# A change to a kernel

A Trainium2 kernel in raw Bass for eight cores. Each change is traced through the code before it is run; then its result is given, and at the end why.

## The inputs

From the reference program:

~~~python
D_MODEL = 1024
BATCH = 16
SEQ = 4096
DEPTH = 1
GRID_W = 64
CTX_LEN = 256
POOL_WIDTH = 512
POOL_WINDOWS = (2, 4, 8, 16)
POOL_GROUPS = len(POOL_WINDOWS)
POOL_GC = POOL_WIDTH // POOL_GROUPS
N_HEADS = 16
N_KV_HEADS = 4
GROUP = N_HEADS // N_KV_HEADS
HEAD_DIM = 64
ATTN_WIDTH = N_HEADS * HEAD_DIM
KV_WIDTH = N_KV_HEADS * HEAD_DIM
WINDOW = 128
Q_BLOCK = 128
ROPE_BASE = 10000.0
ROPE_AXIS_DIM = HEAD_DIM // 2
EPS = 1e-6
NEG_INF = -1e30
SPLITS = (POOL_WIDTH, POOL_WIDTH, ATTN_WIDTH, KV_WIDTH, KV_WIDTH, ATTN_WIDTH, 2 * D_MODEL)
IN_WIDTH = POOL_WIDTH * 2 + ATTN_WIDTH * 2 + KV_WIDTH * 2 + 2 * D_MODEL
K_OFF = 2 * POOL_WIDTH + ATTN_WIDTH
V_OFF = K_OFF + KV_WIDTH
kernel_name = "hybrid_pool_window_gqa_dit_block"
def setup_inputs(seed: int = 0) -> dict:
    key = jax.random.key(seed)
    ks = jax.random.split(key, 16)
    f32 = jnp.float32
    nrm = lambda k, shp, s: jax.random.normal(k, shp, f32) * s
    return {
        "x": nrm(ks[0], (BATCH, SEQ, D_MODEL), 1.0),
        "c": nrm(ks[1], (BATCH, D_MODEL), 1.0),
        "ctx": nrm(ks[2], (BATCH, CTX_LEN, D_MODEL), 1.0),
        "c_ctx": nrm(ks[3], (D_MODEL,), 1.0),
        "w_mod": nrm(ks[4], (DEPTH, D_MODEL, 3 * D_MODEL), 0.5 * D_MODEL ** -0.5),
        "b_mod": nrm(ks[5], (DEPTH, 3 * D_MODEL), 0.02),
        "norm_pre_g": 1.0 + nrm(ks[6], (DEPTH, D_MODEL), 0.05),
        "norm_post_g": 1.0 + nrm(ks[7], (DEPTH, D_MODEL), 0.05),
        "w_in": nrm(ks[8], (DEPTH, D_MODEL, IN_WIDTH), D_MODEL ** -0.5),
        "pool_w": nrm(ks[9], (DEPTH, POOL_GROUPS, POOL_GC, POOL_GC), POOL_GC ** -0.5),
        "pool_scale": 0.5 + nrm(ks[10], (DEPTH, POOL_WIDTH), 0.1),
        "sink": nrm(ks[11], (DEPTH, N_HEADS), 0.5),
        "w_branch_a": nrm(ks[12], (DEPTH, POOL_WIDTH, D_MODEL), POOL_WIDTH ** -0.5),
        "w_branch_b": nrm(ks[13], (DEPTH, ATTN_WIDTH, D_MODEL), ATTN_WIDTH ** -0.5),
        "w_out": nrm(ks[14], (DEPTH, D_MODEL, D_MODEL), D_MODEL ** -0.5),
    }
~~~

## The kernel

This version passes the check below. Parts that the changes do not touch are left out, as marked.

~~~python
import numpy as np
from contextlib import ExitStack
import concourse.bass as bass
import concourse.mybir as mybir
from concourse.ap import AP
from concourse.bass_utils import run_bass_kernel_spmd
F32 = mybir.dt.float32
BF16 = mybir.dt.bfloat16
AF = mybir.ActivationFunctionType
ALU = mybir.AluOpType
D = 1024
NCORES = 8
BPC = 2
CTX = 256
EPS = 1e-6
HP = [0, 4, 1, 5, 2, 6, 3, 7, 8, 12, 9, 13, 10, 14, 11, 15]
POOL_WINDOWS = (2, 4, 8, 16)
ENGINES = ("pe", "act", "dve", "pool", "sp")
class Buf:
    __slots__ = ("name", "last_w", "readers", "excl", "touch")
    def __init__(self, name, excl=False):
        self.name = name
        self.last_w = None
        self.readers = []
        self.touch = 0
        self.excl = excl
class Tracker:
    def __init__(self):
        self.ops = {e: [] for e in ENGINES}
        self.count = {}
        self.known = {e: {} for e in ENGINES}
        self.snap = {}
        self.opn = 0
    def _need(self, eng, ev, waits):
        if ev is None:
            return
        key, val = ev
        if eng == "pe" and key == "pe":
            return
        if self.known[eng].get(key, 0) >= val:
            return
        if val > self.count.get(key, 0):
            raise RuntimeError(f"pending event {ev} needed by {eng}")
        waits[key] = max(waits.get(key, 0), val)
    def _apply_waits(self, eng, waits):
        kn = self.known[eng]
        for key, val in waits.items():
            if kn.get(key, 0) < val:
                kn[key] = val
            sn = self.snap.get((key, val))
            if sn:
                for k2, v2 in sn.items():
                    if kn.get(k2, 0) < v2:
                        kn[k2] = v2
    def emit(self, eng, fn, reads=(), writes=(), inc=True, dma_sem=None):
        waits = {}
        self.opn += 1
# ... lines 58 to 86 left out
        for b in writes:
            b.last_w = ev
            b.readers = []
        self.ops[eng].append((sorted(waits.items()), fn, incspec))
        return ev
    def barrier(self):
        allv = dict(self.count)
        for eng in ENGINES:
            waits = {}
            for key, val in allv.items():
                if val > 0 and self.known[eng].get(key, 0) < val:
                    if eng == "pe" and key == "pe":
                        continue
                    waits[key] = val
            self._apply_waits(eng, waits)
            if waits:
                self.ops[eng].append((sorted(waits.items()), None, None))
    def final_wait(self, eng, keys):
        waits = {k: self.count[k] for k in keys if self.count.get(k, 0) > 0}
        self._apply_waits(eng, waits)
        self.ops[eng].append((sorted(waits.items()), None, None))
    def replay_engine(self, eng, eobj, sems):
        for waits, fn, incspec in self.ops[eng]:
            for key, val in waits:
                eobj.wait_ge(sems[key], val)
            if fn is None:
                continue
            ins = fn(eobj)
            if incspec is not None:
                ins.then_inc(sems[incspec[0]], incspec[1])
# ... lines 117 to 146 left out
def build_program(L, STOP=0):
    NT = L // 128
    nc = bass.Bass("TRN2", target_bir_lowering=False)
    def din(name, shape):
        return nc.dram_tensor(name, list(shape), F32, kind="ExternalInput").ap()
# ... lines 152 to 169 left out
    y_d = nc.dram_tensor("y", [BPC, L, D], F32, kind="ExternalOutput").ap()
    ggs_d = nc.dram_tensor("gg_scr", [BPC, D], F32, kind="ExternalOutput").ap()
    tr = Tracker()
    E = tr.emit
    es = ExitStack()
    semkeys = list(ENGINES)
    def pstep(t):
        return t[:].ap[0][0]
    def view(t, off, dims):
        a = t[:]
        return AP(a.tensor, a.offset + off, [[a.ap[0][0], 128]] + [list(d) for d in dims])
    def pview(t, p0, pn, off, dims):
        a = t[p0:p0 + pn]
        return AP(a.tensor, a.offset + off, [[a.ap[0][0], pn]] + [list(d) for d in dims])
    with es:
        def sb(name, shape, dt, stack=es):
            return stack.enter_context(nc.sbuf_tensor("s_" + name, list(shape), dt))
        Wtok = sb("Wtok", [128, 8, 3072], BF16)
        Wfeat = sb("Wfeat", [128, 8, 2560], BF16)
        Wa = sb("Wa", [128, 4, D], BF16)
        Wb = sb("Wb", [128, 8, D], BF16)
        Wo = sb("Wo", [128, 8, D], BF16)
        Wp = sb("Wp", [128, 4, 128], BF16)
        ident = sb("ident", [128, 128], BF16)
        band = sb("band", [128, 640], BF16)
        mh = sb("mh", [128, 1], F32)
        gs = sb("gs", [128, 32], F32)
        sh = sb("sh", [128, 32], F32)
        gg = sb("gg", [128, D], F32)
        esink = sb("esink", [128, 16], F32)
        kTc = sb("kTc", [128, 2, CTX], BF16)
        vc = sb("vc", [128, 2, 4, 66], BF16)
        NPB = 7
        pball = es.enter_context(nc.psum_tensor("pball", [128, NPB * 512], F32))
        tbank = es.enter_context(nc.psum_tensor("tbank", [128, 1024], BF16))
        pbuf = [Buf(f"pb{i}", excl=True) for i in range(NPB)]
        tbuf = Buf("tbank", excl=True)
        busy = set()
        def claim(js):
            tr.opn += 1
            for j in js:
                pbuf[j].touch = tr.opn
        def next_bank():
            j = min((q for q in range(NPB) if q not in busy), key=lambda q: pbuf[q].touch)
            claim([j])
            return pball[:, j * 512:(j + 1) * 512], pbuf[j]
        def next_pair():
            j = min((q for q in range(NPB - 1) if not busy & {q, q + 1}), key=lambda q: max(pbuf[q].touch, pbuf[q + 1].touch))
            claim([j, j + 1])
            return j, [pbuf[j], pbuf[j + 1]]
        def hold_pair():
            j, bufs = next_pair()
            busy.update((j, j + 1))
            return j, bufs
        def release(j):
            busy.difference_update((j, j + 1))
        def pbv(j, off, dims):
            return view(pball, j * 512 + off, dims)
        B = {}
        def bf(name):
            if name not in B:
                B[name] = Buf(name)
            return B[name]
        dma_sems = []
        def dsem(name):
            if name not in dma_sems:
                dma_sems.append(name)
            return name
        E("pool", lambda e: e.memset(mh[:], -0.5), writes=[bf("mh")])
        def ld(dst_ap, src_ap, bname):
            s_ = dsem("d_" + bname)
            E("sp", lambda e: e.dma_start(out=dst_ap, in_=src_ap), writes=[bf(bname)], dma_sem=s_)
        with ExitStack() as ps_:
            identf = sb("identf", [128, 128], F32, ps_)
            NS = 5
            stg = [sb(f"stg{i}", [128, 1536], F32, ps_) for i in range(NS)]
            pscl = sb("pscl", [128, 512], F32, ps_)
            sinkb = sb("sinkb", [128, 16], F32, ps_)
            E("pool", lambda e: e.memset(identf[:], 0.0), writes=[bf("identf")])
            E("pool", lambda e: e.affine_select(out=identf[:], in_=identf[:], pattern=[[-1, 128]],
                                                compare_op=ALU.not_equal, fill=1.0, base=0, channel_multiplier=1),
              reads=[bf("identf")], writes=[bf("identf")])
            E("pool", lambda e: e.tensor_copy(out=ident[:], in_=identf[:]), reads=[bf("identf")], writes=[bf("ident")])
            ld(pscl[:], pscale_d.partition_broadcast(128), "pscl")
            ld(sinkb[:], sink_d.partition_broadcast(128), "sinkb")
            cast_rr = {"i": 0, "s": 0}
            def load_cast(dst_ap, src_ap, n, dst_buf, mul_ap=None):
                si = cast_rr["s"] % NS
                cast_rr["s"] += 1
                sbuf_ = bf(f"stg{si}")
                s_ = dsem(f"d_stg{si}")
                E("sp", lambda e: e.dma_start(out=stg[si][:, 0:n], in_=src_ap), writes=[sbuf_], dma_sem=s_)
                if mul_ap is not None:
                    E("dve", lambda e: e.tensor_tensor(out=dst_ap, in0=stg[si][:, 0:n], in1=mul_ap, op=ALU.mult),
                      reads=[sbuf_, bf("pscl")], writes=[dst_buf])
# ... lines 265 to 302 left out
            def load_wmod(blk):
                wi = blk % 2
                E("sp", lambda e: e.dma_start(
                    out=wst[wi][:], in_=wmod_d[:, blk * 512:(blk + 1) * 512].rearrange("(k p) n -> p k n", p=128)),
                  writes=[bf(f"wst{wi}")], dma_sem=dsem(f"d_wst{wi}"))
# ... lines 308 to 362 left out
        NX = 3
        NR = 3
        NPT = 6
        xs_ = [sb(f"xt{i}", [128, D], F32) for i in range(NX)]
        ropet = [sb(f"ropet{i}", [128, 128], F32) for i in range(NX)]
        xsb = sb("xsb", [128, D], BF16)
        hT = [sb(f"hT{i}", [128, 8, 128], BF16) for i in range(3)]
        qrot = sb("qrot", [128, D], BF16)
        yb = sb("yb", [128, D], BF16)
        krot = sb("krot", [128, 256], BF16)
        rt1 = sb("rt1", [128, 512], F32)
        rt2 = sb("rt2", [128, 512], F32)
        qT = sb("qT", [128, 8, 128], BF16)
        kT = [sb(f"kT{i}", [128, 2, 128], BF16) for i in range(NR)]
        Vr = [sb(f"Vr{i}", [128, 4, 66], BF16) for i in range(NR)]
        xa = [sb(f"xa{i}", [128, 512], BF16) for i in range(NR)]
        ttmp = sb("ttmp", [128, 512], BF16)
        Gb = sb("Gb", [128, D], BF16)
        Gbr = sb("Gbr", [128, 512], F32)
        Ga = sb("Ga", [128, 512], BF16)
        Tm = sb("Tm", [128, 2, 512], BF16)
        PT = [sb(f"PT{i}", [128, 2, 512], BF16) for i in range(NPT)]
        pooled = sb("pooled", [128, 512], BF16)
        ybT = sb("ybT", [128, 8, 128], BF16)
        mgT = sb("mgT", [128, 8, 128], BF16)
        mu = [sb(f"mu{i}", [128, 512], F32) for i in range(2)]
        mv = sb("mv", [128, 512], F32)
        small = sb("small", [128, 64], F32)
        for i in range(NR):
            E("pool", lambda e, i=i: e.memset(Vr[i][:, :, 64:66], 1.0), writes=[bf(f"Vr{i}")])
        E("pool", lambda e: e.memset(vc[:, :, :, 64:66], 1.0), writes=[bf("vc")])
        c_eps1 = float(D * EPS)
        c_eps2 = float(D * 16.0 * EPS)
# ... lines 396 to 401 left out
        NW = len(work)
        def issue_load(k):
            if k >= NW:
                return
            kind, b, i = work[k]
            slot = k % NX
            src = ctx_d if kind == "ctx" else x_d
            E("sp", lambda e: e.dma_start(out=xs_[slot][:], in_=src[b, i * 128:(i + 1) * 128, :]),
              writes=[bf(f"xt{slot}")], dma_sem=dsem(f"d_x{slot}"))
            if kind == "lat":
                E("sp", lambda e: e.dma_start(out=ropet[slot][:], in_=rope_d[i]), writes=[bf(f"ropet{slot}")],
                  dma_sem=dsem(f"d_rope{slot}"))
        def norm_stat(k):
            if k >= NW:
                return
            xt = xs_[k % NX]
            xb = bf(f"xt{k % NX}")
            E("act", lambda e: e.activation(out=xsb[:], in_=xt[:], func=AF.Square, accum_out=small[:, 0:1]),
              reads=[xb], writes=[bf("xsb"), bf("ss")])
            E("dve", lambda e: e.tensor_scalar_add(out=small[:, 1:2], in0=small[:, 0:1], scalar1=c_eps1), reads=[bf("ss")], writes=[bf("ssb")])
            E("pool", lambda e: e.tensor_tensor(out=small[:, 2:3], in0=small[:, 1:2], in1=mh[:], op=ALU.pow),
              reads=[bf("ssb"), bf("mh")], writes=[bf("rstd")])
        def norm_scale(k):
            if k >= NW:
                return
            xt = xs_[k % NX]
            E("act", lambda e: e.activation(out=xsb[:], in_=xt[:], func=AF.Copy, scale=small[:, 2:3]),
              reads=[bf(f"xt{k % NX}"), bf("rstd")], writes=[bf("xsb")])
        def norm_T(k):
            if k >= NW:
                return
            h3 = k % 3
            j = 2 if work[k][0] == "ctx" else work[k][1]
            for c in range(8):
                E("pe", lambda e, c=c: e.transpose(out=tbank[:, c * 128:(c + 1) * 128], in_=xsb[:, c * 128:(c + 1) * 128], identity=ident[:]),
                  reads=[bf("xsb"), bf("ident")], writes=[tbuf], inc=(c == 7))
            for c in range(8):
                E("dve", lambda e, c=c: e.tensor_scalar(out=hT[h3][:, c, :], in0=tbank[:, c * 128:(c + 1) * 128],
                                                        scalar1=gs[:, c * 4 + j:c * 4 + j + 1], scalar2=sh[:, c * 4 + j:c * 4 + j + 1],
                                                        op0=ALU.mult, op1=ALU.add),
                  reads=[tbuf, bf("gs"), bf("sh")], writes=[bf(f"hT{h3}_{c}")])
        def proj_tok(k, nb):
            pb, pbb = next_bank()
            h3 = k % 3
            for c in range(8):
                E("pe", lambda e, c=c: e.matmul(out=pb, lhsT=hT[h3][:, c, :], rhs=Wtok[:, c, nb * 512:(nb + 1) * 512],
                                                start=(c == 0), stop=(c == 7)),
                  reads=[bf(f"hT{h3}_{c}"), bf("Wtok")], writes=[pbb], inc=(c == 7))
            return pb, pbb
        def rope(pb, pbb, nheads, rslot, out_t, out_off, out_buf):
            n = nheads * 64
            rb = bf(f"ropet{rslot}")
            cc = view(ropet[rslot], 0, [[0, nheads], [1, 64]])
            po = pb.offset
            E("dve", lambda e: e.tensor_tensor(out=view(rt1, 0, [[64, nheads], [1, 64]]), in0=AP(pb.tensor, po, [pb.ap[0], [64, nheads], [1, 64]]), in1=cc, op=ALU.mult),
              reads=[pbb, rb], writes=[bf("rt1")])
            for a in range(2):
                E("dve", lambda e, a=a: e.tensor_tensor(out=view(rt2, 32 * a, [[64, nheads], [16, 2], [1, 16]]),
                                                        in0=AP(pb.tensor, po + 32 * a + 16, [pb.ap[0], [64, nheads], [-16, 2], [1, 16]]),
                                                        in1=view(ropet[rslot], 64 + 32 * a, [[0, nheads], [16, 2], [1, 16]]), op=ALU.mult),
                  reads=[pbb, rb], writes=[bf(f"rt2_{a}")])
            E("pool", lambda e: e.tensor_tensor(out=out_t[:, out_off:out_off + n], in0=rt1[:, 0:n], in1=rt2[:, 0:n], op=ALU.add),
              reads=[bf("rt1"), bf("rt2_0"), bf("rt2_1")], writes=[out_buf])
        def v_copy(pb, pbb, dst, dbuf):
            E("act", lambda e: e.activation(out=dst, in_=AP(pb.tensor, pb.offset + 256, [pb.ap[0], [64, 4], [1, 64]]), func=AF.Copy),
              reads=[pbb], writes=[dbuf])
        def do_kv(k):
            ring = k % NR
            pb, pbb = proj_tok(k, 2)
            rope(pb, pbb, 4, k % NX, krot, 0, bf("krot"))
            v_copy(pb, pbb, Vr[ring][:, :, 0:64], bf(f"Vr{ring}"))
        def do_kT(k):
            ring = k % NR
            for c in range(2):
                E("pe", lambda e, c=c: e.transpose(out=tbank[:, c * 128:(c + 1) * 128], in_=krot[:, c * 128:(c + 1) * 128], identity=ident[:]),
                  reads=[bf("krot"), bf("ident")], writes=[tbuf], inc=(c == 1))
            E("dve", lambda e: e.tensor_copy(out=view(kT[ring], 0, [[1, 256]]), in_=tbank[:, 0:256]), reads=[tbuf], writes=[bf(f"kT{ring}")])
        def do_xa(k):
            ring = k % NR
            pb, pbb = proj_tok(k, 3)
            E("act", lambda e: e.activation(out=xa[ring][:], in_=pb, func=AF.Copy), reads=[pbb], writes=[bf(f"xa{ring}")])
        def do_q(k, nb):
            pb, pbb = proj_tok(k, nb)
            rope(pb, pbb, 8, k % NX, qrot, nb * 512, bf(f"qrot{nb}"))
        def do_qT(k):
            for c in range(8):
                E("pe", lambda e, c=c: e.transpose(out=tbank[:, c * 128:(c + 1) * 128], in_=qrot[:, c * 128:(c + 1) * 128], identity=ident[:]),
                  reads=[bf(f"qrot{c // 4}"), bf("ident")], writes=[tbuf], inc=(c == 7))
            E("dve", lambda e: e.tensor_copy(out=view(qT, 0, [[1, 1024]]), in_=tbank[:, :]), reads=[tbuf], writes=[bf("qT")])
        def stage_ctx(k):
            t = work[k][2]
            pb, pbb = proj_tok(k, 2)
            E("act", lambda e: e.activation(out=krot[:], in_=AP(pb.tensor, pb.offset, [pb.ap[0], [1, 256]]), func=AF.Copy), reads=[pbb], writes=[bf("krot")])
            v_copy(pb, pbb, vc[:, t, :, 0:64], bf("vc"))
            for c in range(2):
                E("pe", lambda e, c=c: e.transpose(out=tbank[:, c * 128:(c + 1) * 128], in_=krot[:, c * 128:(c + 1) * 128], identity=ident[:]),
                  reads=[bf("krot"), bf("ident")], writes=[tbuf], inc=(c == 1))
            E("dve", lambda e: e.tensor_copy(out=kTc[:, :, t * 128:(t + 1) * 128], in_=view(tbank, 0, [[128, 2], [1, 128]])),
              reads=[tbuf], writes=[bf("kTc")])
        pt_next = [0]
        late_out = []
        def attend(k):
            _, b, i = work[k]
            ring, rprev, rnext = k % NR, (k - 1) % NR, (k + 1) % NR
            slot = k % NX
            h3 = k % 3
            nk = k + 1 if i < NT - 1 else None
            blocks = {"self": (kT[ring], bf(f"kT{ring}"), 0, 128, Vr[ring], bf(f"Vr{ring}"), 0, None)}
            if i > 0:
                blocks["prev"] = (kT[rprev], bf(f"kT{rprev}"), 0, 128, Vr[rprev], bf(f"Vr{rprev}"), 0, 1)
            if i < NT - 1:
                blocks["next"] = (kT[rnext], bf(f"kT{rnext}"), 0, 128, Vr[rnext], bf(f"Vr{rnext}"), 0, -1)
            for t in range(2):
                blocks[f"c{t}"] = (kTc, bf("kTc"), t * 128, CTX, vc, bf("vc"), t * 264, None)
            held = {0: {}, 1: {}}
            def qk(p, name):
                if name not in blocks:
                    return
                kt, kb, koff, kpitch, _, _, _, tri = blocks[name]
                j, bufs = next_pair()
                for par in range(2):
                    rhs_q = pview(qT, 64 * par, 64, p * 512, [[128, 4], [1, 128]])
                    lk = pview(kt, 64 * par, 64, p * kpitch + koff, [[1, 128]])
                    E("pe", lambda e, par=par, rhs_q=rhs_q, lk=lk: e.matmul(out=pbv(j, par * 512, [[1, 512]]), lhsT=lk, rhs=rhs_q, start=True, stop=True),
                      reads=[kb, bf("qT")], writes=[bufs[par]])
                s = pt_next[0] % NPT
                pt_next[0] += 1
                held[p][name] = s
                E("act", lambda e: e.activation(out=view(PT[s], 0, [[1, 1024]]), in_=pbv(j, 0, [[1, 1024]]), func=AF.Exp, scale=0.125),
                  reads=bufs, writes=[bf(f"PT{s}")])
                if tri is not None:
                    E("pool", lambda e: e.affine_select(out=view(PT[s], 0, [[128, 8], [1, 128]]), in_=view(PT[s], 0, [[128, 8], [1, 128]]),
                                                        pattern=[[0, 8], [-tri, 128]], compare_op=ALU.is_ge, fill=0.0, base=0,
                                                        channel_multiplier=tri),
                      reads=[bf(f"PT{s}")], writes=[bf(f"PT{s}")])
            def pv(p):
                j, bufs = hold_pair()
                names = list(held[p])
                for par in range(2):
                    for r in range(4):
                        for ti, name in enumerate(names):
                            _, _, _, _, vt, vb, voff, _ = blocks[name]
                            s = held[p][name]
                            last = ti == len(names) - 1
                            E("pe", lambda e, par=par, r=r, ti=ti, s=s, vt=vt, voff=voff, last=last: e.matmul(
                                out=pbv(j, par * 512 + r * 128, [[1, 65]]), lhsT=PT[s][:, par, r * 128:(r + 1) * 128],
                                rhs=view(vt, voff + (2 * p + par) * 66, [[1, 65]]), start=(ti == 0), stop=last),
                              reads=[bf(f"PT{s}"), vb], writes=[bufs[par]], inc=(r == 3 and last))
                d0 = 8 + 16 * p
                den = view(small, d0, [[4, 2], [1, 4]])
                E("dve", lambda e: e.tensor_tensor(out=den, in0=pbv(j, 64, [[512, 2], [128, 4]]),
                                                   in1=view(esink, 8 * p, [[1, 2], [2, 4]]), op=ALU.add),
                  reads=bufs + [bf("esink")], writes=[bf(f"den{p}")])
                E("dve", lambda e: e.reciprocal(out=small[:, d0 + 8:d0 + 16], in_=small[:, d0:d0 + 8]), reads=[bf(f"den{p}")], writes=[bf(f"rec{p}")])
                E("pool", lambda e: e.tensor_tensor(out=view(Gbr, 0, [[256, 2], [64, 4], [1, 64]]), in0=view(Gb, p * 512, [[64, 2], [128, 4], [1, 64]]),
                                                    in1=view(small, d0 + 8, [[4, 2], [1, 4], [0, 64]]), op=ALU.mult),
                  reads=[bf("Gb0"), bf("Gb1"), bf(f"rec{p}")], writes=[bf("Gbr")])
                def fin():
                    release(j)
                    E("dve", lambda e: e.tensor_tensor(out=view(yb, p * 512, [[64, 2], [128, 4], [1, 64]]), in0=pbv(j, 0, [[512, 2], [128, 4], [1, 64]]),
                                                       in1=view(Gbr, 0, [[256, 2], [64, 4], [1, 64]]), op=ALU.mult),
                      reads=bufs + [bf("Gbr")], writes=[bf(f"yb{p}")])
                return fin
            def feat_group(ch0):
                pb, pbb = next_bank()
                for c4 in range(4):
                    ch = ch0 + c4
                    for c in range(8):
                        E("pe", lambda e, c4=c4, ch=ch, c=c: e.matmul(
                            out=pb[:, c4 * 128:(c4 + 1) * 128], lhsT=Wfeat[:, c, ch * 128:(ch + 1) * 128], rhs=hT[h3][:, c, :],
                            start=(c == 0), stop=(c == 7)),
                          reads=[bf(f"hT{h3}_{c}"), bf("Wfeat")], writes=[pbb], inc=(c == 7 and c4 == 3))
                return pb, pbb
            def silu_gate(pb, pbb, dst, dbuf):
                E("act", lambda e: e.activation(out=ttmp[:], in_=pb, func=AF.Tanh, scale=0.5), reads=[pbb], writes=[bf("ttmp")])
                E("dve", lambda e: e.scalar_tensor_tensor(out=dst, in0=ttmp[:], scalar=1.0, in1=pb, op0=ALU.add, op1=ALU.mult),
                  reads=[bf("ttmp"), pbb], writes=[dbuf])
            def do_gb(nb):
                pb, pbb = proj_tok(k, 4 + nb)
                silu_gate(pb, pbb, Gb[:, nb * 512:(nb + 1) * 512], bf(f"Gb{nb}"))
            def do_ga():
                pb, pbb = feat_group(0)
                silu_gate(pb, pbb, Ga[:], bf("Ga"))
            def do_gm(half, rd):
                pb, pbb = feat_group(4 + half * 8 + rd * 4)
                E("act", lambda e: e.activation(out=Tm[:, half, :], in_=pb, func=AF.Tanh, scale=0.5), reads=[pbb], writes=[bf(f"Tm{half}")])
            def do_pool1():
                pb, pbb = next_bank()
                for g in range(4):
                    def mm(rs, c0, c1, boff, start, stop, g=g):
                        E("pe", lambda e: e.matmul(out=pb[:, g * 128 + c0:g * 128 + c1], lhsT=xa[rs][:, g * 128:(g + 1) * 128],
                                                   rhs=band[:, boff:boff + c1 - c0], start=start, stop=stop),
                          reads=[bf(f"xa{rs}"), bf("band")], writes=[pbb], inc=(g == 3 and rs == (rnext if i < NT - 1 else rprev)))
                    mid, edge = g * 128, 512 + g * 32
                    if i == 0:
                        mm(ring, 0, 8, edge, True, True)
                        mm(ring, 8, 128, mid + 8, True, False)
                    elif i == NT - 1:
                        mm(ring, 120, 128, edge + 8, True, True)
                        mm(ring, 0, 120, mid, True, False)
                    else:
                        mm(ring, 0, 128, mid, True, False)
                    if i > 0:
                        mm(rprev, 0, 8, edge + 16, False, i == NT - 1)
                    if i < NT - 1:
                        mm(rnext, 120, 128, edge + 24, False, True)
                E("dve", lambda e: e.tensor_copy(out=pooled[:], in_=pb), reads=[pbb], writes=[bf("pooled")])
            def do_pool2():
                pb, pbb = next_bank()
                for g in range(4):
                    E("pe", lambda e, g=g: e.matmul(out=pb[:, g * 128:(g + 1) * 128], lhsT=Wp[:, g, :], rhs=pooled[:, g * 128:(g + 1) * 128],
                                                    start=True, stop=True),
                      reads=[bf("pooled"), bf("Wp")], writes=[pbb], inc=(g == 3))
                E("dve", lambda e: e.tensor_tensor(out=pooled[:], in0=pb, in1=Ga[:], op=ALU.mult),
                  reads=[pbb, bf("Ga")], writes=[bf("pooled")])
            def do_A(rd):
                pa, pab = next_bank()
                for c4 in range(4):
                    cd = rd * 4 + c4
                    for c in range(4):
                        E("pe", lambda e, c4=c4, cd=cd, c=c: e.matmul(out=pa[:, c4 * 128:(c4 + 1) * 128], lhsT=Wa[:, c, cd * 128:(cd + 1) * 128],
                                                                     rhs=pooled[:, c * 128:(c + 1) * 128], start=(c == 0), stop=(c == 3)),
                          reads=[bf("pooled"), bf("Wa")], writes=[pab], inc=(c == 3 and c4 == 3))
                E("dve", lambda e: e.scalar_tensor_tensor(out=mu[rd][:], in0=Tm[:, 0, :], scalar=1.0, in1=pa, op0=ALU.add, op1=ALU.mult),
                  reads=[bf("Tm0"), pab], writes=[bf(f"mu{rd}")])
            def do_B(rd):
                pbk, pbkb = next_bank()
                for c4 in range(4):
                    cd = rd * 4 + c4
                    for c in range(8):
                        E("pe", lambda e, c4=c4, cd=cd, c=c: e.matmul(out=pbk[:, c4 * 128:(c4 + 1) * 128], lhsT=Wb[:, c, cd * 128:(cd + 1) * 128],
                                                                     rhs=ybT[:, c, :], start=(c == 0), stop=(c == 7)),
                          reads=[bf(f"ybT{c // 4}"), bf("Wb")], writes=[pbkb], inc=(c == 7 and c4 == 3))
                E("dve", lambda e: e.scalar_tensor_tensor(out=mv[:], in0=Tm[:, 1, :], scalar=1.0, in1=pbk, op0=ALU.add, op1=ALU.mult),
                  reads=[bf("Tm1"), pbkb], writes=[bf("mv")])
                E("pool", lambda e: e.tensor_tensor(out=view(mgT, rd * 512, [[1, 512]]), in0=mu[rd][:], in1=mv[:], op=ALU.add),
                  reads=[bf(f"mu{rd}"), bf("mv")], writes=[bf(f"mgT{rd}")])
            def do_ybT():
                for c in range(8):
                    E("pe", lambda e, c=c: e.transpose(out=tbank[:, c * 128:(c + 1) * 128], in_=yb[:, c * 128:(c + 1) * 128], identity=ident[:]),
                      reads=[bf(f"yb{c // 4}"), bf("ident")], writes=[tbuf], inc=(c == 7))
                for hh in range(2):
                    E("dve", lambda e, hh=hh: e.tensor_copy(out=view(ybT, hh * 512, [[1, 512]]), in_=tbank[:, hh * 512:(hh + 1) * 512]),
                      reads=[tbuf], writes=[bf(f"ybT{hh}")])
            def do_out():
                j, bufs = hold_pair()
                for kh in range(2):
                    for nb in range(2):
                        for c in range(4 * kh, 4 * kh + 4):
                            E("pe", lambda e, nb=nb, c=c: e.matmul(out=pbv(j, nb * 512, [[1, 512]]), lhsT=mgT[:, c, :], rhs=Wo[:, c, nb * 512:(nb + 1) * 512],
                                                                   start=(c == 0), stop=(c == 7)),
                              reads=[bf(f"mgT{c // 4}"), bf("Wo")], writes=[bufs[nb]], inc=(c == 7))
                E("act", lambda e: e.activation(out=xsb[:], in_=pbv(j, 0, [[1, 1024]]), func=AF.Square, accum_out=small[:, 3:4]),
                  reads=bufs, writes=[bf("xsb"), bf("ss2")])
                E("dve", lambda e: e.tensor_scalar_add(out=small[:, 5:6], in0=small[:, 3:4], scalar1=c_eps2), reads=[bf("ss2")], writes=[bf("ss2s")])
                E("pool", lambda e: e.tensor_tensor(out=small[:, 6:7], in0=small[:, 5:6], in1=mh[:], op=ALU.pow),
                  reads=[bf("ss2s"), bf("mh")], writes=[bf("r2")])
                def fin():
                    release(j)
                    for nb in range(2):
                        sc_, scb = (mv, bf("mv")) if nb else (Gbr, bf("Gbr"))
                        E("dve", lambda e, nb=nb, sc_=sc_: e.scalar_tensor_tensor(out=sc_[:], in0=pbv(j, nb * 512, [[1, 512]]), scalar=small[:, 6:7],
                                                                                 in1=gg[:, nb * 512:(nb + 1) * 512], op0=ALU.mult, op1=ALU.mult),
                          reads=[bufs[nb], bf("r2"), bf("gg")], writes=[scb])
                        E("pool", lambda e, nb=nb, sc_=sc_: e.tensor_tensor(out=xs_[slot][:, nb * 512:(nb + 1) * 512], in0=xs_[slot][:, nb * 512:(nb + 1) * 512],
                                                                           in1=sc_[:], op=ALU.add),
                          reads=[scb, bf(f"xt{slot}")], writes=[bf(f"xt{slot}")])
                    E("sp", lambda e: e.dma_start(out=y_d[b, i * 128:(i + 1) * 128, :], in_=xs_[slot][:]), reads=[bf(f"xt{slot}")],
                      writes=[bf(f"xt{slot}")], dma_sem=dsem(f"d_y{slot}"))
                return fin
            qk(0, "self")
            if nk is not None:
                do_kv(nk)
            qk(0, "prev")
            fin = late_out.pop()() if late_out else None
            qk(0, "c0")
            if nk is not None:
                do_kT(nk)
                do_q(nk, 0)
            if fin is not None:
                fin()
            issue_load(k + 2)
            qk(0, "next")
            if nk is not None:
                do_q(nk, 1)
            qk(0, "c1")
            if nk is not None:
                do_xa(nk)
            qk(1, "self")
            do_gb(0)
            fin0 = pv(0)
            qk(1, "prev")
            do_gb(1)
            do_pool1()
            qk(1, "next")
            fin0()
            do_ga()
            qk(1, "c0")
            do_gm(0, 0)
            qk(1, "c1")
            do_pool2()
            if nk is not None:
                do_qT(nk)
            norm_stat(k + 2)
            do_gm(1, 0)
            fin1 = pv(1)
            do_A(0)
            do_gm(0, 1)
            norm_scale(k + 2)
            fin1()
            do_ybT()
            do_A(1)
            do_B(0)
            norm_T(k + 2)
            do_gm(1, 1)
            do_B(1)
            late_out.append(do_out)
            if nk is None:
                late_out.pop()()()
        def fetch(k):
            issue_load(k)
            norm_stat(k)
            norm_scale(k)
            norm_T(k)
        issue_load(1)
        fetch(0)
        norm_stat(1)
        norm_scale(1)
        norm_T(1)
        for k in range(NW):
            kind, b, i = work[k]
            if kind == "ctx":
                if i == 0:
                    E("sp", lambda e, b=b: e.dma_start(out=gg[:], in_=ggs_d[b:b + 1, :].partition_broadcast(128)),
                      reads=[bf("ggs")], writes=[bf("gg")], dma_sem=dsem("d_gg"))
                stage_ctx(k)
                fetch(k + 2)
                continue
            if i == 0:
                do_kv(k)
                do_q(k, 0)
                do_q(k, 1)
                do_kT(k)
                do_xa(k)
                do_qT(k)
            attend(k)
        tr.final_wait("sp", [k for k in dma_sems if k.startswith("d_y")])
        print("sbuf remaining", nc.sbuf_bytes_remaining, {e: len(tr.ops[e]) for e in ENGINES})
        sems = {}
        for k in list(ENGINES) + dma_sems:
            sems[k] = es.enter_context(nc.semaphore(k))
        with nc.Block() as block:
            @block.sync
            def _(e):
                tr.replay_engine("sp", e, sems)
            @block.scalar
            def _(e):
                tr.replay_engine("act", e, sems)
            @block.vector
            def _(e):
                tr.replay_engine("dve", e, sems)
            @block.gpsimd
            def _(e):
                tr.replay_engine("pool", e, sems)
            @block.tensor
            def _(e):
                tr.replay_engine("pe", e, sems)
# ... lines 769 to 802 left out
_PROGRAMS = {}
# ... lines 804 to 809 left out
    Bn, L, _ = x.shape
# ... lines 811 to 831 left out
def kernel(**inputs):
    return kernel_impl(**inputs)
~~~

## The check

Each version is built for the chip and then run in the instruction-level simulator with its race detector on. The run must end, and the outputs must be finite and agree with the reference within bounds. A version can fail by a data race, a semaphore race, a deadlock, NaN or inf, wrong values, a read of memory that it has not written, or a refusal by the build. The simulator fills memory that was never written with NaN and refuses most reads of bytes that still belong to an earlier tile.

## Change 1, to the kernel above

~~~diff
--- before.py
+++ after.py
@@ -190,7 +190,6 @@
         Wb = sb("Wb", [128, 8, D], BF16)
         Wo = sb("Wo", [128, 8, D], BF16)
         Wp = sb("Wp", [128, 4, 128], BF16)
-        ident = sb("ident", [128, 128], BF16)
         band = sb("band", [128, 640], BF16)
         mh = sb("mh", [128, 1], F32)
         gs = sb("gs", [128, 32], F32)
@@ -199,11 +198,9 @@
         esink = sb("esink", [128, 16], F32)
         kTc = sb("kTc", [128, 2, CTX], BF16)
         vc = sb("vc", [128, 2, 4, 66], BF16)
-        NPB = 7
+        NPB = 8
         pball = es.enter_context(nc.psum_tensor("pball", [128, NPB * 512], F32))
-        tbank = es.enter_context(nc.psum_tensor("tbank", [128, 1024], BF16))
         pbuf = [Buf(f"pb{i}", excl=True) for i in range(NPB)]
-        tbuf = Buf("tbank", excl=True)
         busy = set()
         def claim(js):
             tr.opn += 1
@@ -240,16 +237,10 @@
             s_ = dsem("d_" + bname)
             E("sp", lambda e: e.dma_start(out=dst_ap, in_=src_ap), writes=[bf(bname)], dma_sem=s_)
         with ExitStack() as ps_:
-            identf = sb("identf", [128, 128], F32, ps_)
             NS = 5
             stg = [sb(f"stg{i}", [128, 1536], F32, ps_) for i in range(NS)]
             pscl = sb("pscl", [128, 512], F32, ps_)
             sinkb = sb("sinkb", [128, 16], F32, ps_)
-            E("pool", lambda e: e.memset(identf[:], 0.0), writes=[bf("identf")])
-            E("pool", lambda e: e.affine_select(out=identf[:], in_=identf[:], pattern=[[-1, 128]],
-                                                compare_op=ALU.not_equal, fill=1.0, base=0, channel_multiplier=1),
-              reads=[bf("identf")], writes=[bf("identf")])
-            E("pool", lambda e: e.tensor_copy(out=ident[:], in_=identf[:]), reads=[bf("identf")], writes=[bf("ident")])
             ld(pscl[:], pscale_d.partition_broadcast(128), "pscl")
             ld(sinkb[:], sink_d.partition_broadcast(128), "sinkb")
             cast_rr = {"i": 0, "s": 0}
@@ -380,7 +371,7 @@
         Gb = sb("Gb", [128, D], BF16)
         Gbr = sb("Gbr", [128, 512], F32)
         Ga = sb("Ga", [128, 512], BF16)
-        Tm = sb("Tm", [128, 2, 512], BF16)
+        Tm = sb("Tm", [128, 3, 512], BF16)
         PT = [sb(f"PT{i}", [128, 2, 512], BF16) for i in range(NPT)]
         pooled = sb("pooled", [128, 512], BF16)
         ybT = sb("ybT", [128, 8, 128], BF16)
@@ -427,19 +418,23 @@
             xt = xs_[k % NX]
             E("act", lambda e: e.activation(out=xsb[:], in_=xt[:], func=AF.Copy, scale=small[:, 2:3]),
               reads=[bf(f"xt{k % NX}"), bf("rstd")], writes=[bf("xsb")])
+        def turn(name, out, src, reads, writes):
+            E("sp", lambda e: e.dma_start_transpose(out=out, in_=src), reads=reads, writes=writes, dma_sem=dsem("t_" + name))
         def norm_T(k):
+            if k >= NW:
+                return
+            h3 = k % 3
+            turn(f"x{h3}", hT[h3][:], xsb[:], [bf("xsb")], [bf(f"hT{h3}_{c}") for c in range(8)])
+        def modulate(k):
             if k >= NW:
                 return
             h3 = k % 3
             j = 2 if work[k][0] == "ctx" else work[k][1]
             for c in range(8):
-                E("pe", lambda e, c=c: e.transpose(out=tbank[:, c * 128:(c + 1) * 128], in_=xsb[:, c * 128:(c + 1) * 128], identity=ident[:]),
-                  reads=[bf("xsb"), bf("ident")], writes=[tbuf], inc=(c == 7))
-            for c in range(8):
-                E("dve", lambda e, c=c: e.tensor_scalar(out=hT[h3][:, c, :], in0=tbank[:, c * 128:(c + 1) * 128],
+                E("dve", lambda e, c=c: e.tensor_scalar(out=hT[h3][:, c, :], in0=hT[h3][:, c, :],
                                                         scalar1=gs[:, c * 4 + j:c * 4 + j + 1], scalar2=sh[:, c * 4 + j:c * 4 + j + 1],
                                                         op0=ALU.mult, op1=ALU.add),
-                  reads=[tbuf, bf("gs"), bf("sh")], writes=[bf(f"hT{h3}_{c}")])
+                  reads=[bf(f"hT{h3}_{c}"), bf("gs"), bf("sh")], writes=[bf(f"hT{h3}_{c}")])
         def proj_tok(k, nb):
             pb, pbb = next_bank()
             h3 = k % 3
@@ -472,10 +467,7 @@
             v_copy(pb, pbb, Vr[ring][:, :, 0:64], bf(f"Vr{ring}"))
         def do_kT(k):
             ring = k % NR
-            for c in range(2):
-                E("pe", lambda e, c=c: e.transpose(out=tbank[:, c * 128:(c + 1) * 128], in_=krot[:, c * 128:(c + 1) * 128], identity=ident[:]),
-                  reads=[bf("krot"), bf("ident")], writes=[tbuf], inc=(c == 1))
-            E("dve", lambda e: e.tensor_copy(out=view(kT[ring], 0, [[1, 256]]), in_=tbank[:, 0:256]), reads=[tbuf], writes=[bf(f"kT{ring}")])
+            turn(f"k{ring}", kT[ring][:], krot[:], [bf("krot")], [bf(f"kT{ring}")])
         def do_xa(k):
             ring = k % NR
             pb, pbb = proj_tok(k, 3)
@@ -483,21 +475,14 @@
         def do_q(k, nb):
             pb, pbb = proj_tok(k, nb)
             rope(pb, pbb, 8, k % NX, qrot, nb * 512, bf(f"qrot{nb}"))
-        def do_qT(k):
-            for c in range(8):
-                E("pe", lambda e, c=c: e.transpose(out=tbank[:, c * 128:(c + 1) * 128], in_=qrot[:, c * 128:(c + 1) * 128], identity=ident[:]),
-                  reads=[bf(f"qrot{c // 4}"), bf("ident")], writes=[tbuf], inc=(c == 7))
-            E("dve", lambda e: e.tensor_copy(out=view(qT, 0, [[1, 1024]]), in_=tbank[:, :]), reads=[tbuf], writes=[bf("qT")])
+        def do_qT(k, nb):
+            turn(f"q{nb}", qT[:, nb * 4:nb * 4 + 4, :], qrot[:, nb * 512:(nb + 1) * 512], [bf(f"qrot{nb}")], [bf(f"qT{nb}")])
         def stage_ctx(k):
             t = work[k][2]
             pb, pbb = proj_tok(k, 2)
             E("act", lambda e: e.activation(out=krot[:], in_=AP(pb.tensor, pb.offset, [pb.ap[0], [1, 256]]), func=AF.Copy), reads=[pbb], writes=[bf("krot")])
             v_copy(pb, pbb, vc[:, t, :, 0:64], bf("vc"))
-            for c in range(2):
-                E("pe", lambda e, c=c: e.transpose(out=tbank[:, c * 128:(c + 1) * 128], in_=krot[:, c * 128:(c + 1) * 128], identity=ident[:]),
-                  reads=[bf("krot"), bf("ident")], writes=[tbuf], inc=(c == 1))
-            E("dve", lambda e: e.tensor_copy(out=kTc[:, :, t * 128:(t + 1) * 128], in_=view(tbank, 0, [[128, 2], [1, 128]])),
-              reads=[tbuf], writes=[bf("kTc")])
+            turn("kc", kTc[:, :, t * 128:(t + 1) * 128], krot[:], [bf("krot")], [bf("kTc")])
         pt_next = [0]
         late_out = []
         def attend(k):
@@ -514,26 +499,30 @@
             for t in range(2):
                 blocks[f"c{t}"] = (kTc, bf("kTc"), t * 128, CTX, vc, bf("vc"), t * 264, None)
             held = {0: {}, 1: {}}
-            def qk(p, name):
-                if name not in blocks:
-                    return
-                kt, kb, koff, kpitch, _, _, _, tri = blocks[name]
-                j, bufs = next_pair()
-                for par in range(2):
-                    rhs_q = pview(qT, 64 * par, 64, p * 512, [[128, 4], [1, 128]])
-                    lk = pview(kt, 64 * par, 64, p * kpitch + koff, [[1, 128]])
-                    E("pe", lambda e, par=par, rhs_q=rhs_q, lk=lk: e.matmul(out=pbv(j, par * 512, [[1, 512]]), lhsT=lk, rhs=rhs_q, start=True, stop=True),
-                      reads=[kb, bf("qT")], writes=[bufs[par]])
-                s = pt_next[0] % NPT
-                pt_next[0] += 1
-                held[p][name] = s
-                E("act", lambda e: e.activation(out=view(PT[s], 0, [[1, 1024]]), in_=pbv(j, 0, [[1, 1024]]), func=AF.Exp, scale=0.125),
-                  reads=bufs, writes=[bf(f"PT{s}")])
-                if tri is not None:
-                    E("pool", lambda e: e.affine_select(out=view(PT[s], 0, [[128, 8], [1, 128]]), in_=view(PT[s], 0, [[128, 8], [1, 128]]),
-                                                        pattern=[[0, 8], [-tri, 128]], compare_op=ALU.is_ge, fill=0.0, base=0,
-                                                        channel_multiplier=tri),
-                      reads=[bf(f"PT{s}")], writes=[bf(f"PT{s}")])
+            def qk(*which):
+                todo = [(p, name) for p, name in which if name in blocks]
+                got = []
+                for p, name in todo:
+                    kt, kb, koff, kpitch, _, _, _, _ = blocks[name]
+                    j, bufs = next_pair()
+                    got.append((j, bufs))
+                    for par in range(2):
+                        rhs_q = pview(qT, 64 * par, 64, p * 512, [[128, 4], [1, 128]])
+                        lk = pview(kt, 64 * par, 64, p * kpitch + koff, [[1, 128]])
+                        E("pe", lambda e, j=j, par=par, rhs_q=rhs_q, lk=lk: e.matmul(out=pbv(j, par * 512, [[1, 512]]), lhsT=lk, rhs=rhs_q, start=True, stop=True),
+                          reads=[kb, bf(f"qT{p}")], writes=[bufs[par]], inc=(par == 1))
+                for (p, name), (j, bufs) in zip(todo, got):
+                    tri = blocks[name][7]
+                    s = pt_next[0] % NPT
+                    pt_next[0] += 1
+                    held[p][name] = s
+                    E("act", lambda e, s=s, j=j: e.activation(out=view(PT[s], 0, [[1, 1024]]), in_=pbv(j, 0, [[1, 1024]]), func=AF.Exp, scale=0.125),
+                      reads=bufs, writes=[bf(f"PT{s}")])
+                    if tri is not None:
+                        E("pool", lambda e, s=s, tri=tri: e.affine_select(out=view(PT[s], 0, [[128, 8], [1, 128]]), in_=view(PT[s], 0, [[128, 8], [1, 128]]),
+                                                                         pattern=[[0, 8], [-tri, 128]], compare_op=ALU.is_ge, fill=0.0, base=0,
+                                                                         channel_multiplier=tri),
+                          reads=[bf(f"PT{s}")], writes=[bf(f"PT{s}")])
             def pv(p):
                 j, bufs = hold_pair()
                 names = list(held[p])
@@ -584,7 +573,8 @@
                 silu_gate(pb, pbb, Ga[:], bf("Ga"))
             def do_gm(half, rd):
                 pb, pbb = feat_group(4 + half * 8 + rd * 4)
-                E("act", lambda e: e.activation(out=Tm[:, half, :], in_=pb, func=AF.Tanh, scale=0.5), reads=[pbb], writes=[bf(f"Tm{half}")])
+                t = half * (1 + rd)
+                E("act", lambda e: e.activation(out=Tm[:, t, :], in_=pb, func=AF.Tanh, scale=0.5), reads=[pbb], writes=[bf(f"Tm{t}")])
             def do_pool1():
                 pb, pbb = next_bank()
                 for g in range(4):
@@ -632,17 +622,12 @@
                         E("pe", lambda e, c4=c4, cd=cd, c=c: e.matmul(out=pbk[:, c4 * 128:(c4 + 1) * 128], lhsT=Wb[:, c, cd * 128:(cd + 1) * 128],
                                                                      rhs=ybT[:, c, :], start=(c == 0), stop=(c == 7)),
                           reads=[bf(f"ybT{c // 4}"), bf("Wb")], writes=[pbkb], inc=(c == 7 and c4 == 3))
-                E("dve", lambda e: e.scalar_tensor_tensor(out=mv[:], in0=Tm[:, 1, :], scalar=1.0, in1=pbk, op0=ALU.add, op1=ALU.mult),
-                  reads=[bf("Tm1"), pbkb], writes=[bf("mv")])
+                E("dve", lambda e: e.scalar_tensor_tensor(out=mv[:], in0=Tm[:, 1 + rd, :], scalar=1.0, in1=pbk, op0=ALU.add, op1=ALU.mult),
+                  reads=[bf(f"Tm{1 + rd}"), pbkb], writes=[bf("mv")])
                 E("pool", lambda e: e.tensor_tensor(out=view(mgT, rd * 512, [[1, 512]]), in0=mu[rd][:], in1=mv[:], op=ALU.add),
                   reads=[bf(f"mu{rd}"), bf("mv")], writes=[bf(f"mgT{rd}")])
-            def do_ybT():
-                for c in range(8):
-                    E("pe", lambda e, c=c: e.transpose(out=tbank[:, c * 128:(c + 1) * 128], in_=yb[:, c * 128:(c + 1) * 128], identity=ident[:]),
-                      reads=[bf(f"yb{c // 4}"), bf("ident")], writes=[tbuf], inc=(c == 7))
-                for hh in range(2):
-                    E("dve", lambda e, hh=hh: e.tensor_copy(out=view(ybT, hh * 512, [[1, 512]]), in_=tbank[:, hh * 512:(hh + 1) * 512]),
-                      reads=[tbuf], writes=[bf(f"ybT{hh}")])
+            def do_ybT(p):
+                turn(f"y{p}", ybT[:, p * 4:p * 4 + 4, :], yb[:, p * 512:(p + 1) * 512], [bf(f"yb{p}")], [bf(f"ybT{p}")])
             def do_out():
                 j, bufs = hold_pair()
                 for kh in range(2):
@@ -669,65 +654,72 @@
                     E("sp", lambda e: e.dma_start(out=y_d[b, i * 128:(i + 1) * 128, :], in_=xs_[slot][:]), reads=[bf(f"xt{slot}")],
                       writes=[bf(f"xt{slot}")], dma_sem=dsem(f"d_y{slot}"))
                 return fin
-            qk(0, "self")
+            prior = late_out.pop() if late_out else None
+            qk((0, "self"), (0, "prev"))
             if nk is not None:
                 do_kv(nk)
-            qk(0, "prev")
-            fin = late_out.pop()() if late_out else None
-            qk(0, "c0")
+                do_kT(nk)
+            if prior:
+                prior[0](0)
+            qk((0, "c0"), (0, "c1"))
+            if prior:
+                prior[0](1)
             if nk is not None:
-                do_kT(nk)
                 do_q(nk, 0)
+            qk((0, "next"), (1, "self"))
+            fin = prior[1]() if prior else None
+            fin0 = pv(0)
             if fin is not None:
                 fin()
             issue_load(k + 2)
-            qk(0, "next")
+            qk((1, "prev"), (1, "c0"))
             if nk is not None:
                 do_q(nk, 1)
-            qk(0, "c1")
+            do_gb(0)
+            fin0()
+            do_ybT(0)
+            if nk is not None:
+                do_qT(nk, 0)
+            qk((1, "c1"), (1, "next"))
+            if nk is not None:
+                do_qT(nk, 1)
+            do_gb(1)
             if nk is not None:
                 do_xa(nk)
-            qk(1, "self")
-            do_gb(0)
-            fin0 = pv(0)
-            qk(1, "prev")
-            do_gb(1)
+            do_ga()
+            norm_stat(k + 2)
             do_pool1()
-            qk(1, "next")
-            fin0()
-            do_ga()
-            qk(1, "c0")
             do_gm(0, 0)
-            qk(1, "c1")
+            norm_scale(k + 2)
+            norm_T(k + 2)
+            fin1 = pv(1)
             do_pool2()
-            if nk is not None:
-                do_qT(nk)
-            norm_stat(k + 2)
             do_gm(1, 0)
-            fin1 = pv(1)
+            fin1()
+            do_ybT(1)
             do_A(0)
             do_gm(0, 1)
-            norm_scale(k + 2)
-            fin1()
-            do_ybT()
+            modulate(k + 2)
             do_A(1)
-            do_B(0)
-            norm_T(k + 2)
             do_gm(1, 1)
-            do_B(1)
-            late_out.append(do_out)
+            late_out.append((do_B, do_out))
             if nk is None:
-                late_out.pop()()()
+                late_out.pop()
+                do_B(0)
+                do_B(1)
+                do_out()()
         def fetch(k):
             issue_load(k)
             norm_stat(k)
             norm_scale(k)
             norm_T(k)
+            modulate(k)
         issue_load(1)
         fetch(0)
         norm_stat(1)
         norm_scale(1)
         norm_T(1)
+        modulate(1)
         for k in range(NW):
             kind, b, i = work[k]
             if kind == "ctx":
@@ -743,7 +735,8 @@
                 do_q(k, 1)
                 do_kT(k)
                 do_xa(k)
-                do_qT(k)
+                do_qT(k, 0)
+                do_qT(k, 1)
             attend(k)
         tr.final_wait("sp", [k for k in dma_sems if k.startswith("d_y")])
         print("sbuf remaining", nc.sbuf_bytes_remaining, {e: len(tr.ops[e]) for e in ENGINES})
~~~

### Trace

1. The diff, in order.
   - `ident`, `identf` and their three Pool instructions go. `tbank`/`tbuf` go, and `NPB` becomes 8.
   - `Tm` grows to three slices.
   - `turn` issues `dma_start_transpose` on SP with semaphores `t_x*`, `t_k*`, `t_kc`, `t_q*`, `t_y*`.
   - `norm_T` becomes a DMA, and `modulate` scales `hT` in place on DVE.
   - `do_kT`, `do_qT(k, nb)`, `stage_ctx` and `do_ybT(p)` use `turn`. `qT` is tracked as `qT0`/`qT1`.
   - `qk` takes several (p, name) pairs and emits all matmuls before the exponentials.
   - `do_gm`/`do_B` use `Tm0`, `Tm1`, `Tm2`.
   - The body of `attend` is reordered; `do_B` and `do_out` of tile k-1 move into tile k.
   - `fetch`, the prologue and the `i == 0` path follow the new names.

2. PSUM space. `pball` is 8 × 512 × 4 = 16384 bytes per partition, exactly the eight banks the Trainium skill gives. `tbank` is gone, so it fits. No printed line still uses `tbank` or `ident`; the omitted preparation lines cannot be inspected.

3. Are the transposes legal? Each source is bf16 in SBUF with 128 partitions, each destination is SBUF, and the issuer is SP. The Trainium skill's DMA page asks for HWDGE, two-byte data and a partition count that is a multiple of 16; all hold. All of them issue from `"sp"`, so there is one transposing stream, and the corruption that page describes needs two. The column blocks map as `hT[h3][:, c, :]`, the layout the PE version produced. How the builder reads the three-dimensional destination is not printed.

4. Semaphores of the transposes. `t_kc` serves t = 0 and t = 1. Both calls write `bf("kTc")`, so the second depends on the first through `last_w`, and the increments should be separated by a wait. `t_q0` is the same through `qT0`. For `t_x0`, `modulate` writes `hT0_c` after waiting on the transpose, and the next `turn` into that slot follows that DVE event. The omitted part of `emit` records this; the passing loads rely on the same `writes` argument.

5. Can the two pairs in one `qk` overlap before the exponentials read them? `next_pair` claims the first pair, which gives its banks the newest touch. At most one pair is held at any `qk`: `do_out`'s pair is released by `fin()` before `qk((1, "prev"), (1, "c0"))`, leaving `fin0`'s. With a pair held at 3,4, banks 0–2 and 5–7 still give two disjoint pairs; with 1,2 held, 3–7 do. A disjoint pair always has an older touch and wins. With `inc=(par == 1)`, `bufs[0]` is covered by the next PE increment, since PE completes in order.

6. Are `PT` slots reused too soon? In a middle tile the exponentials before `pv(0)` take six slots: self, prev, c0, c1, next of p = 0 and self of p = 1. `NPT` is 6, so the seventh allocation comes after `pv(0)` has been emitted. It reuses a slot whose PE readers are recorded. No loss here.

7. Rings and names. `do_kv(nk)` and `do_kT(nk)` precede `(0, "next")`, and `do_xa(nk)` precedes `do_pool1`. `do_qT(nk, 0)` follows every p = 0 score, and `do_qT(nk, 1)` follows `(1, "c1")` and `(1, "next")`. The deferred `do_B` reads `Tm1`, `Tm2`, `mu0`, `mu1` and `ybT` before tile k rewrites any of them.

8. Does `pv(0)` still have its gate? Outside `fin`, `pv` emits a Pool multiply with `in0=view(Gb, p * 512, [[64, 2], [128, 4], [1, 64]])` into `Gbr`. For p = 0 this reads `Gb[:, 0:512]`, written by `do_gb(0)`. The old order was `do_gb(0)` and then `fin0 = pv(0)`. The new order is `fin0 = pv(0)`, `fin()`, `issue_load(k + 2)`, `qk(...)`, `do_q(nk, 1)`, `do_gb(0)`. The read now comes before the write of the same tile.

9. First latent tile, by hand. `late_out` is empty, so `prior` is `None`. The scores of p = 0 run, then `pv(0)`. The Pool instruction lists `bf("Gb0")` and `bf("Gb1")`, whose `last_w` is `None`, since `silu_gate` inside `do_gb` is the only printed writer and has not been called. `_need` returns at `if ev is None`, so nothing waits and nothing raises. `Gb` has no initial memset.

10. What do those bytes hold? `Gb` is allocated after the `ps_` scope closes. Summing the tensors ahead of it gives 12288 + 1536 + 2048 + 6144 + 2048 + 2048 + 512 + 4096 + 2048 + 1536 + 1584 + 3072 + 1024 = 39984 bytes, so it lies about that far past that scope's start. `stg` (30720), `pscl` and `sinkb` end at 32832, and `wst` plausibly follows, though its allocation is not printed. The bytes are thus either never written or left by a preparation tensor. In the second case fp32 weights read as bf16 halves would also give huge values and some NaN.

11. Later tiles fail too. `pv(0)` takes the gate of tile k-1. In addition, `fin()` of `do_out` now runs between `pv(0)` and `fin0()`, and its nb = 0 branch writes `Gbr`. So `fin0` multiplies by the scaled output half instead of the gate. The tracker orders these accesses, so there is no race, only wrong numbers. `pv(1)` comes after both `do_gb` calls and is sound, and `fin1` has no write of `Gbr` in between.

12. Weighing. The transposes, banks, slots and semaphores close on the printed lines, apart from how the builder takes the destination shape. The read of `Gb` in the first latent tile happens on every schedule, before any writer, and is met before the stale gate or the overwritten `Gbr`. The forecast is a read of memory the kernel has not written or that holds an earlier tensor's bytes. NaN on the way is the nearest alternative, with wrong values behind it.

Verdict before the run: it reads memory that it has not written, or goes out of bounds (chance of passing: 3 in 100).

### Result

The version read memory that it had not written, or went out of bounds.

~~~text
RuntimeError: Attempt to read data for sbuf tensor s_Gb (id: 67) accessed memory that's potentially conflicting with
  - s_screp1 (line 186, 
~~~

## Trying a fix

Steps 8 to 10 found it: `s_Gb` (id 67) is read by the Pool multiply of `pv(0)` before `do_gb(0)`, over bytes of `s_screp1`; line 186 is that tensor's, and the message is cut. Step 11's `Gbr` overwrite is mended too.

~~~diff
--- before.py
+++ after.py
@@ -669,12 +669,12 @@
             qk((0, "next"), (1, "self"))
             fin = prior[1]() if prior else None
-            fin0 = pv(0)
             if fin is not None:
                 fin()
+            do_gb(0)
+            fin0 = pv(0)
             issue_load(k + 2)
             qk((1, "prev"), (1, "c0"))
             if nk is not None:
                 do_q(nk, 1)
-            do_gb(0)
             fin0()
             do_ybT(0)
~~~

The gate is written before `pv(0)` reads it, and `fin()` finishes with `Gbr` before `pv(0)` fills it for `fin0`. `pv(0)` still precedes the seventh `PT` slot, and `do_out`'s pair is released before the next is held, so no bank or slot count grows. The remaining risk is a fault the first one hid, chiefly how the transposes fill three-dimensional destinations. A pass is likelier than not. Chance of passing: 72 in 100.

The patched version passed the check.

The pass confirms the order of `do_gb(0)`, `pv(0)` and `fin0()` under the check, and the patched version was not run on a chip. The patch cures the read of `Gb`. The move of `fin()` removes the `Gbr` overwrite as the code shows, but no run tested it alone. Given up are the place of `pv(0)` between `do_out` and its `fin()` and the place of `do_gb(0)` after `do_q(nk, 1)`; the rest of the change stays. Line 186 of the message, counted from the printed line marks, is the `return` inside `sb`, which all tensors made by `sb` share, so it does not by itself identify `s_screp1`.

## Why change 1 failed

A tile's gate has to be written before the Pool multiply in `pv(0)` reads it, and a buffer with no recorded writer supplies no wait. The stated check refuses most reads of bytes that still belong to an earlier tile. Before the change, `do_gb(0)` stood directly ahead of `fin0 = pv(0)`. For the second fault, `Gbr` may have no other writer between `pv(0)` and `fin0()`.

A chip would be harmed, as the code shows: the first tile gates with leftover bytes, and later tiles with the previous tile's gate or an overwritten `Gbr`. Neither effect on a chip was run.

The trace in hindsight. Step 8 decided it, by setting the old order of `do_gb(0)` and `pv(0)` against the new one; step 9 followed it to the first tile.

Step 1 says that `do_out` of tile k-1 moves into tile k; that is false, since the old body already ran it there through `late_out.pop()()`. Only `do_B` is newly deferred, and `do_out` moves later within tile k.

Step 9's "so nothing waits" is too broad: the same Pool instruction lists `bf(f"rec{p}")`, written by the DVE reciprocal. Of its reads, the two `Gb` entries supply no wait.

The sums of step 10 recount to 39984, 30720 and 32832. Its "`wst` plausibly follows" was a guess about unprinted allocations. The message settles the open choice of step 10 for bytes of an earlier tensor. It names `s_screp1`, whose contents are not printed, so the "fp32 weights" of step 10 stay a guess.

The second fault in step 11, the overwritten `Gbr`, is real in the code, was not reached by the failing run, and is absent from the patched version. Step 11 states it for all later tiles, but a tile with `i == 0` has no `prior`, because the last tile of a batch empties `late_out`; such a tile meets only the stale gate. Steps 4 and 9 lean on the omitted part of `emit`.

To carry over. When a change reorders the stages of a loop body, list what each moved call reads at the moment it is emitted, including work outside its deferred closure, and check that the writer of the value it means to read, in this trip or an earlier one, comes first, with no rewrite in between. Check also that nothing emitted between such a call and its deferred finish writes the scratch buffer they share.
